# A change to a kernel

A Trainium2 kernel in raw Bass. Each change is traced through the code before it is run; then its result is given, and at the end why.

## The inputs

From the reference program:

~~~python
D_MODEL = 1024
BATCH = 1
SEQ = 256
DEPTH = 4
GRID_W = 64
CTX_LEN = 256
N_MIXERS = 3
Q_BLOCK = 128
ROPE_THETA = 10000.0
EPS = 1e-6
NEG_INF = -1e30
CONV_WIDTH = 3
N_MOD = 6
A_HEADS = 8
A_KV_HEADS = 2
A_HEAD_DIM = D_MODEL // A_HEADS
FILTER_BANDS = 16
FILTER_EMB_DIM = 1 + 2 * FILTER_BANDS
FILTER_WIDTH = 64
FILTER_SIN_FREQ = 1.0
DECAY_TARGET = 1e-2
DECAY_FAST_PCT = 0.3
DECAY_SLOW_PCT = 1.5
C_HEADS = 16
C_KV_HEADS = 2
C_HEAD_DIM = D_MODEL // C_HEADS
WINDOW = 128
D_FF = 2816
N_A = (DEPTH + 2) // 3
N_B = (DEPTH + 1) // 3
N_C = DEPTH // 3
kernel_name = "hybrid_interleaved_dit_ctx_prefix"
_drawn_inputs = setup_inputs
def setup_inputs(seed: int = 0) -> dict:
    key = jax.random.key(seed)
    ks = iter(jax.random.split(key, 40))
    def nrm(shape, scale=1.0):
        return jax.random.normal(next(ks), shape, jnp.float32) * scale
    d = D_MODEL
    a_cols = (A_HEADS + 2 * A_KV_HEADS) * A_HEAD_DIM
    c_cols = (C_HEADS + 2 * C_KV_HEADS) * C_HEAD_DIM
    return {
        'x': nrm((BATCH, SEQ, d)),
        'c': nrm((BATCH, d)),
        'ctx': nrm((BATCH, CTX_LEN, d)),
        'c_ctx': nrm((d,)),
        'mod_w': nrm((DEPTH, d, N_MOD * d), d ** -0.5),
        'mod_b': nrm((DEPTH, N_MOD * d), 0.02),
        'norm_g': 1.0 + nrm((DEPTH, 4, d), 0.05),
        'ffn_w_up': nrm((DEPTH, d, 2 * D_FF), d ** -0.5),
        'ffn_conv_w': nrm((DEPTH, CONV_WIDTH, D_FF), CONV_WIDTH ** -0.5),
        'ffn_conv_b': nrm((DEPTH, D_FF), 0.02),
        'ffn_w_down': nrm((DEPTH, D_FF, d), D_FF ** -0.5),
        'a_w_qkv': nrm((N_A, d, a_cols), d ** -0.5),
        'a_q_gain': 1.0 + nrm((N_A, A_HEAD_DIM), 0.05),
        'a_k_gain': 1.0 + nrm((N_A, A_HEAD_DIM), 0.05),
        'a_w_out': nrm((N_A, A_HEADS * A_HEAD_DIM, d), (A_HEADS * A_HEAD_DIM) ** -0.5),
        'b_w_in': nrm((N_B, d, 3 * d), d ** -0.5),
        'b_b_in': nrm((N_B, 3 * d), 0.02),
        'b_conv_w': nrm((N_B, CONV_WIDTH, 3 * d), CONV_WIDTH ** -0.5),
        'b_conv_b': nrm((N_B, 3 * d), 0.02),
        'b_f_w1': nrm((N_B, FILTER_EMB_DIM, FILTER_WIDTH), FILTER_EMB_DIM ** -0.5),
        'b_f_b1': nrm((N_B, FILTER_WIDTH), 0.1),
        'b_f_w2': nrm((N_B, FILTER_WIDTH, FILTER_WIDTH), FILTER_WIDTH ** -0.5),
        'b_f_b2': nrm((N_B, FILTER_WIDTH), 0.1),
        'b_f_w3': nrm((N_B, FILTER_WIDTH, FILTER_WIDTH), FILTER_WIDTH ** -0.5),
        'b_f_b3': nrm((N_B, FILTER_WIDTH), 0.1),
        'b_f_w4': nrm((N_B, FILTER_WIDTH, 2 * d), FILTER_WIDTH ** -0.5),
        'b_skip': nrm((N_B, d)),
        'b_w_out': nrm((N_B, d, d), d ** -0.5),
        'b_b_out': nrm((N_B, d), 0.02),
        'c_w_qkv': nrm((N_C, d, c_cols), d ** -0.5),
        'c_b_qkv': nrm((N_C, c_cols), 0.02),
        'c_sink': nrm((N_C, C_HEADS)),
        'c_w_out': nrm((N_C, C_HEADS * C_HEAD_DIM, d), (C_HEADS * C_HEAD_DIM) ** -0.5),
        'c_b_out': nrm((N_C, d), 0.02),
    }
def setup_inputs(seed=0):
    import zlib
    import numpy as np
    out = dict(_drawn_inputs(seed))
    spreads = {}
    factors = {'ffn_conv_b': 4.547,
     'a_q_gain': 4.871,
     'a_k_gain': 4.345,
     'b_b_in': 3.776,
     'b_conv_b': 4.085,
     'b_b_out': 23.629,
     'c_b_qkv': 4.864,
     'c_sink': 8.0,
     'c_b_out': 4.963}
    for name, (base, spread) in spreads.items():
        noise = np.random.default_rng([zlib.crc32(name.encode()), seed]).standard_normal(out[name].shape)
        drawn = base * np.exp(spread * noise) if base else spread * noise
        out[name] = jnp.asarray(drawn.astype(out[name].dtype))
    for name, factor in factors.items():
        out[name] = (out[name] * factor).astype(out[name].dtype)
    return out
~~~

## The kernel

This version passes the check below. Parts that the changes do not touch are left out, as marked.

~~~python
import math
from contextlib import ExitStack
import numpy as np
import concourse.bass as bass
from concourse import mybir
F32 = mybir.dt.float32
F32R = mybir.dt.float32r
ALU = mybir.AluOpType
ACT = mybir.ActivationFunctionType
AX = mybir.AxisListType
P = 128
D = 1024
KT = D // P
SEQ = 256
CTX = 256
TOK = SEQ + CTX
DEPTH = 4
GRID_W = 64
# ... lines 19 to 21 left out
TW = 256
HW = D // 2
A_HEADS, A_KV, A_DH = 8, 2, 128
C_HEADS, C_KV, C_DH = 16, 2, 64
FEMB, FW = 33, 64
NMOD = 6
MB = NMOD * D // TW
NFREQ = 2 * SEQ
KIND = [i % 3 for i in range(DEPTH)]
# ... lines 31 to 40 left out
TILES = []
# ... lines 42 to 66 left out
CH = {0: [[8, 9], [0, 1], [2, 3], [4, 5], [6, 7], [10, 11]],
# ... lines 68 to 75 left out
def constants():
    f = np.float32
    out = {}
    def rope(dh):
        axis = dh // 2
        inv = np.power(f(10000.0), -np.arange(0, axis, 2, dtype=f) / f(axis)).astype(f)
        t = np.arange(SEQ)
        ang = np.concatenate([(t // GRID_W).astype(f)[:, None] * inv[None],
                              (t % GRID_W).astype(f)[:, None] * inv[None]], axis=-1)
        half = dh // 2
        cos, sin = np.zeros((P, SEQ), f), np.zeros((P, SEQ), f)
# ... lines 87 to 96 left out
    cos, sin, rot = rope(A_DH)
    out["k_rope_a"] = np.concatenate([cos, sin, rot], axis=1)
    cos, sin, rot = rope(C_DH)
# ... lines 100 to 106 left out
    for b in range(2):
        q = b * P + np.arange(P)[:, None]
        mask[b, :, :SEQ] = np.where(np.abs(np.arange(SEQ)[None, :] - q) <= 128, 0.0, -1e30)
    out["k_rope_c"] = np.concatenate([cos, sin] + mats + [mask[0], mask[1]], axis=1)
    pick = np.zeros((P, 2), f)
# ... lines 112 to 114 left out
    out["k_ident"] = np.concatenate([np.eye(P, dtype=f), 1.0 - np.eye(P, 1, dtype=f), pick], axis=1)
    t = np.linspace(0.0, 1.0, SEQ, dtype=f)[:, None]
    omega = (f(2.0 * math.pi / SEQ) * np.arange(SEQ, dtype=f)).astype(f)
    bands = np.linspace(1e-4, 15, 16, dtype=f)
    ang = (omega[:, None] * bands[None, :]).astype(f)
# ... lines 120 to 140 stand in the diff
    with es:
        def sem(name):
            return es.enter_context(nc.semaphore(name))
        slab_words = 55200
# ... lines 145 to 154 left out
        H = place("h", [P, 4, D])
        U_AT = cur[0]
        UH = place("u_hi", [P, KT, TOK], F32R)
# ... lines 158 to 168 left out
        SQ_AT = cur[0]
        SQ = place("squares", [P, 2, TOK])
        CV = place("conv", [P, 2, TOK])
        MR = place("mod_raw", [P, 2, 2, HW])
        MA_AT = cur[0]
        MA = [place("mod_acc0", [P, 2, HW]), place("mod_acc1", [P, 2, HW], at=SQ_AT)]
# ... lines 175 to 178 left out
        SEL = place("one_hot", [P, 32 + MB - 1])
# ... lines 180 to 193 left out
        ident = ident_t[:, 0:P]
# ... lines 195 to 197 left out
        DIAG = CV[:, 1, :].rearrange("p (b t) -> p b t", b=4)
        MT = MA[0][:, 0, 0:P]
        def region(*items):
            got, at = [], M0
            for name, shape, off in items:
                at = M0 + off if off is not None else at
                n = 4 * math.prod(shape[1:])
                assert at + n <= M_END, name
                got.append(place(name, shape, at=at))
                at += n
            return got
        (TO,) = region(("gated", [P, 4, 4, TW], 0))
        (BA,) = region(("bias_attn", [P, 4, TW], 4 * 8 * TOK))
        (BH,) = region(("bias_hyena", [P, 4, TW], 4 * 16 * TOK))
        (GA,) = region(("gate_attn", [P, 2, 4, TW], 4 * 16 * TOK))
        (GH,) = region(("gate_hyena", [P, 2, 4, TW], 4 * (24 * TOK + 5 * D + 12 * P)))
        (XJ,) = region(("x_squares", [P, D], 4 * (26 * TOK + ROPE_COLS) + 16 * D + 4 * NPAR * P))
        (QK, KD, VT, RT, RC, MROW, PT, PB) = region(
            ("qkv", [P, 12, TOK], 0), ("k_dup", [P, C_KV, TOK], None), ("v_tok", [P, 4, 2 * P], None),
# ... lines 217 to 225 stand in the diff
                            ("x1v_tok", [P, 2, 2, 512], None), ("idft", [P, 4, SEQ], None))
        MG = [None] * 4
        MG += region(*((f"mod_unit{s}", [P, KT, TW], 8 * D * (s - 4)) for s in range(4, 8)))
        MG += region(*((f"mod_unit{s}", [P, KT, TW], 4 * (20 * TOK + ROPE_COLS) + 8 * D * (s - 8)) for s in range(8, 11)))
        FA = place("f_act", [P, 2, SEQ], at=SQ_AT)
# ... lines 231 to 238 left out
        modp = es.enter_context(nc.psum_tensor("modp", [P, 512], F32))
        hi2 = es.enter_context(nc.psum_tensor("hi2", [P, 2, 512], F32))
        bank = [lo4[:, 0, :], lo4[:, 1, :], lo4[:, 2, :], lo4[:, 3, :], stat[:, :], modp[:, :], hi2[:, 0, :], hi2[:, 1, :]]
        raw_in = [sem("raw_in0"), sem("raw_in1"), sem("raw_in2")]
        hi_ready, lo_ready, tile_done = sem("hi_ready"), sem("lo_ready"), sem("tile_done")
        mod_in = [sem("mod_in0"), sem("mod_in1")]
        mod_step, mod_reduced, mod_final = sem("mod_step"), sem("mod_reduced"), sem("mod_final")
        mod_rows, mod_cols = sem("mod_rows"), sem("mod_cols")
        rows_in, rows_clear, const_in, x_in, tab_in = (sem("rows_in"), sem("rows_clear"), sem("const_in"),
                                                       sem("x_in"), sem("tab_in"))
        start_in = sem("start_in")
        consts_set, par_turned, par_ready, silu_ready = (sem("consts_set"), sem("par_turned"), sem("par_ready"),
                                                         sem("silu_ready"))
        x_done, x_biased, x_sq, x_base, x_root, x_t = (sem("x_done"), sem("x_biased"), sem("x_sq"), sem("x_base"),
                                                       sem("x_root"), sem("x_t"))
        h_added, h_sq, h_rooted, diag_ready = sem("h_added"), sem("h_sq"), sem("h_rooted"), sem("diag_ready")
        u_turned, u_diff = sem("u_turned"), sem("u_diff")
        gr_turned, gr_rows, gs_out, g_in, b_in = (sem("gr_turned"), sem("gr_rows"), sem("gs_out"), sem("g_in"),
                                                  sem("b_in"))
        c_in = sem("c_in")
        uh_ready, u_ready = sem("uh_ready"), sem("u_ready")
        group_in = [None] * 4 + [sem(f"group_in{g}") for g in range(4, len(MG))]
        group_done, group_rows, group_cols = sem("group_done"), sem("group_rows"), sem("group_cols")
        tap0, tap1, conv_done, silu_done = sem("tap0"), sem("tap1"), sem("conv_done"), sem("silu_done")
        mf_ready, mh_ready, ml_ready = sem("mf_ready"), sem("mh_ready"), sem("ml_ready")
        out_stored = sem("out_stored")
        q_evac, q_sq, q_turned, q_root, q_cos, q_roped = (sem("q_evac"), sem("q_sq"), sem("q_turned"), sem("q_root"),
                                                          sem("q_cos"), sem("q_roped"))
        v_turned, v_ready = sem("v_turned"), sem("v_ready")
        s_ready, s_max, s_exp, s_norm, sink_set = (sem("s_ready"), sem("s_max"), sem("s_exp"), sem("s_norm"),
                                                   sem("sink_set"))
        p_turned, p_evac, pv_done, ao_hi, ao_lo = (sem("p_turned"), sem("p_evac"), sem("pv_done"), sem("ao_hi"),
                                                   sem("ao_lo"))
# ... lines 272 to 279 stand in the diff
        def col(name, r, n=1):
            return par[:, ROW0[name] + r:ROW0[name] + r + n]
        ATT = [i for i in range(DEPTH) if KIND[i] != 1]
        EV = {i: 12 if KIND[i] == 0 else 10 for i in ATT}
        HEADS = {i: A_HEADS if KIND[i] == 0 else C_HEADS for i in ATT}
# ... lines 285 to 288 left out
        NH = {i: len(HALVES[i]) for i in ATT}
        GROUPS = {i: HEADS[i] // STEP[i] for i in ATT}
# ... lines 291 to 297 left out
        PAIRS = []
# ... lines 299 to 301 left out
        PAIR0 = {(ph, i): q for q, (ph, i, t) in enumerate(PAIRS) if t == 0}
        def released(q):
            ph, i, t = PAIRS[q]
            if ph == "in" and KIND[i] != 1:
                return q_evac, ahead(EV, i) + sum(len(cs) for cs in CH[i][:t + 1])
            if ph == "in":
                return z_evac, 2 * t + 2
            return (conv_done, i * FM + t + 2) if t % 2 == 0 else (mf_ready, i * FM + t + 1)
# ... lines 310 to 317 left out
        def evacuated(i, r):
            c = r if KIND[i] == 0 or r < 8 else 8
            order = [x for cs in CH[i] for x in cs]
            return ahead(EV, i) + order.index(c) + 1
# ... lines 322 to 327 left out
        XN = [2 * v for v in OV]
        X0N = [sum(XN[:k]) for k in range(2 * DEPTH)]
        B0 = [2 * sum(UV[:k]) for k in range(2 * DEPTH)]
# ... lines 331 to 336 stand in the diff
            if b == XN[k] - 1:
                return tile_done, XFIRST[k] + XTILES[k] * (h + 1)
            return x_done, 2 * (X0N[k] - k) + h * (XN[k] - 1) + b + 1
# ... lines 340 to 450 left out
        def _(pe):
            mm = nc.tensor.matmul
            def reduce_mod(k):
# ... lines 454 to 461 left out
                for v in range(2):
                    at = MB - 1 - (2 * u + v)
                    for j in range(4):
                        last = mm(modp[32 * j:32 * j + 32, 0:P], SEL[:, at:at + 32], MA[u % 2][:, v, j * P:(j + 1) * P],
# ... lines 466 to 475 left out
            def unit_rows(r):
# ... lines 477 to 480 left out
                for k in range(KT):
                    j = 32 * (k % 4)
                    last = mm(modp[j:j + 32, TW:2 * TW], S2[:, 2 * k:2 * k + 32], MG[s][:, k, :], start=(k < 4), stop=(k >= 4))
                last.then_inc(group_done, 1)
                turning.append(r)
            def unit_cols():
# ... lines 487 to 490 left out
                for cc in range(2):
                    c = 2 * UNIT_COLS[r] + cc
                    last = mm(modp[:, c:c + NMOD * KT + 1:NMOD * KT], MROW[:, r % 2, cc * P:(cc + 1) * P], pick,
                              start=True, stop=True)
                last.then_inc(group_cols, 1)
            def tile(n, q, N, hi, lo, first, last, kt0=0, arrive=None, s0=0, done=True, after=None, free=()):
                nr, w = TILES[n][3], TILES[n][5]
                b0 = 2 * (q % 2)
# ... lines 499 to 527 left out
            def first_tiles(n, q, sub, widths):
                def evacuated_out(t):
# ... lines 530 to 532 left out
                    last = (0, XN[k] - 1) if t == 0 else (1, XN[k] - 1)
                    return (x_sq, x_count(k, *last)), (x_t, x_count(k, *last))
                V = UV[sub]
                for v in range(V):
                    ts = [t for t in range(2) if v * SEQ < widths[t]]
                    for t in ts:
                            late = v == 0 and V > 1 and t == 1
                            tile(n + t, q + t, (v + 1) * SEQ, UH, UL, True, True, s0=v * SEQ,
                                 free=evacuated_out(t) if v == 0 else (),
# ... lines 542 to 546 left out
            def u_turns(k, v, cs):
                pe.wait_ge(diag_ready, B0[k] + 2 * v + 2)
                for c in cs:
# ... lines 550 to 559 left out
                    for e in range(2):
                        b = 2 * v + e
                        last = mm(u_slot(v, c)[:, e * P:(e + 1) * P], H[:, b, c * P:(c + 1) * P], DIAG[:, b, :],
                                  start=True, stop=True)
                    last.then_inc(u_turned, 1)
            def x_phase(k, X, Y, arrive, free):
# ... lines 566 to 583 left out
                for t in range(2 * nt - 2):
                    n, (h, tt) = n0 + t, divmod(t, nt)
                    nr, kt = TILES[n][3], kts[tt]
# ... lines 587 to 614 left out
                for b in range(NB):
                    if nt == 2:
                        enter(1, b)
                    for x in range(2):
                        if b == 0:
                            pe.wait_ge(lo_ready, n + x + 1)
                        nr, kt = TILES[n + x][3], kts[nt - 2 + x]
# ... lines 622 to 637 left out
            for t in range(NPAR):
                last = nc.tensor.transpose(bank[6 + t // 4][:, (t % 4) * P:(t % 4 + 1) * P], PR[:, t, :], ident)
# ... lines 640 to 647 left out
            def start_turns(p, v):
# ... lines 649 to 652 left out
                for c in (2 * p, 2 * p + 1):
                    for e in range(2):
                        b = 2 * v + e
                        at = (c % 2) * SEQ + e * P
                        last = mm(start_slot(p, v)[:, at:at + P], H[:, b, c * P:(c + 1) * P], DIAG[:, b, :],
                                  start=True, stop=True)
                    last.then_inc(u_turned, 1)
            def start_part(p, n):
# ... lines 661 to 663 left out
                for k in (2 * p, 2 * p + 1):
                    if n == 0:
                        pe.wait_ge(*u_part(0, 1, k))
                    for m in range(2):
# ... lines 668 to 670 left out
                        last = mm(o, l3[:, k, c], UH[:, k, :], start=False, stop=(k == KT - 1))
# ... lines 672 to 726 left out
            def turn_v(i, j):
                pe.wait_ge(q_evac, ahead(EV, i) + EV[i])
                src = QK[:, EV[i] - VCH[i] + j, :]
                for t in range(4):
                    last = nc.tensor.transpose(o_bank(i, j)[:, t * P:(t + 1) * P], src[:, t * P:(t + 1) * P], ident)
                last.then_inc(v_turned, 1)
            def scores(i, xs):
                A, G, part = KIND[i] == 0, ahead(NH, i), HEADS[i] // 2
# ... lines 735 to 747 left out
                for b in range(subs):
                    for x in xs:
# ... lines 750 to 752 left out
                        else:
                            ps = slice(64 * (h % 2), 64 * (h % 2) + 64)
# ... lines 755 to 762 left out
            def attention(i, issued):
                G, A = ahead(NH, i), KIND[i] == 0
                KN, W = KINDS[i], STEP[i]
                part = HEADS[i] // 2
                def turn(x):
                    h, t = HALVES[i][x]
                    pe.wait_ge(s_norm, G + x + 1)
                    if x >= 2:
                        pe.wait_ge(p_evac, G + x - 1)
                    elif x == 0:
                        pe.wait_ge(*released(PAIR0["in", i] + 4))
                    p = PB[:, x % 6, :]
                    for kt in range(4 if t < 2 else 2):
                        for b in range(1 if t < 2 else 2):
                            at = kt * (1 if t < 2 else 2) + b
                            src = kt * P if t < 2 else (CTX if A else CTX + 4) * b + kt * P
                            last = nc.tensor.transpose(t_bank(i, x)[:, at * P:(at + 1) * P], p[:, src:src + P], ident)
                    last.then_inc(p_turned, 1)
                def pv(g, piece):
# ... lines 782 to 790 left out
                    for u in range(2):
                        kt = 2 + u if piece == 2 else 2 * piece + u
                        for h in heads:
# ... lines 794 to 796 left out
                            if A:
                                last = mm(o_bank(i, g)[:, s], VT[:, kt, kv * P:(kv + 1) * P], src,
                                          start=(kt == 0 or piece == 2 and u == 0), stop=(kt == 3))
                            else:
                                e = C_DH * (h % 2)
                                last = mm(o_bank(i, g)[e:e + C_DH, s], VT[:, kt, kv * C_DH:(kv + 1) * C_DH], src,
# ... lines 803 to 816 left out
            def filter_stage(t):
                if t < 3:
                    if t == 0:
                        pe.wait_ge(tab_in, TAB_AT[1])
                        pe.wait_ge(gr_rows, 2)
                        mm(bank[6][0:FW, 0:SEQ], FWT[0:FEMB, 0:FW], ZT[0:FEMB, :], start=True, stop=True).then_inc(f_mm, 1)
                    else:
                        pe.wait_ge(f_sin, t)
                        w = FW if t == 1 else 2 * FW
                        mm(bank[6][0:w, 0:SEQ], FWT[0:FW, t * FW:t * FW + w], FA[0:FW, t % 2, :], start=True,
                           stop=True).then_inc(f_mm, 1)
                elif t < 7:
                    tt, hf = divmod(t - 3, 2)
                    pe.wait_ge(f_sin, 3)
                    if t > 3:
# ... lines 832 to 882 stand in the diff
                        for j in range(4):
# ... lines 884 to 898 stand in the diff
                if KIND[i] == 1:
                    first_tiles(n0, q0, 2 * i, (TOK, TOK))
                    filter_stage(0)
                    filter_stage(1)
# ... lines 903 to 911 stand in the diff
                    issued = 0 if KIND[i] == 2 else 3 if i == 0 else 4
                    def after(k, i=i, t=0, issued=issued):
                        for j in TURN_AT[i].get(t, {}).get(k, []):
# ... lines 915 to 929 left out
                    free = lambda b, i=i: ((p_evac, ahead(NH, i) + NH[i]),) if b < 2 else ((ao_lo, ahead(GROUPS, i) + GROUPS[i] - 3 + b),)
# ... lines 931 to 938 left out
        def _(act):
# ... lines 940 to 1054 left out
            def exps(i, x):
                G, A = ahead(NH, i), KIND[i] == 0
# ... lines 1057 to 1064 left out
                if t < 2:
# ... lines 1066 to 1069 left out
                    last = f(dst, src, ACT.Exp, scale=sc, bias=sl[:, 1, 0:1], accum_out=sl[:, 2, 0:1])
                else:
                    for b in range(2):
# ... lines 1073 to 1078 left out
                        last = f(dst, src, ACT.Exp, scale=sc, bias=sl[:, 1, b:b + 1], accum_out=sl[:, 2, b:b + 1])
                last.then_inc(s_exp, 1)
            def attention_in(i):
# ... lines 1082 to 1092 left out
                def evac(t):
                    b0 = 2 * ((q0 + t) % 2)
# ... lines 1095 to 1128 left out
            def attention(i):
                G, GG = ahead(NH, i), ahead(GROUPS, i)
# ... lines 1131 to 1157 left out
            def hyena_in():
                n0, q0 = FIRST["in", 1], PAIR0["in", 1]
                for t in range(12):
                    hi(n0 + t + 2)
                    act.wait_ge(tile_done, n0 + t + 1)
                    for m in range(2):
# ... lines 1164 to 1166 left out
                        else:
                            s, isv = divmod(t - 4, 2)
                            cm = (8 + 8 * isv) + 2 * s + m
                            dst = VC[:, m, :] if isv else XV[:, 2 * s + m, :]
                        if c >= 2:
                            act.wait_ge(z_conv, c - 1)
                        f(CV[:, m, :], bank[2 * ((q0 + t) % 2) + m], ACT.Identity, bias=col("b_b_in", cm)).then_inc(z_evac, 1)
                        act.wait_ge(z_evac, c + 1)
                        f(dst, CV[:, m, :], ACT.Identity, scale=col("b_conv_w", 3 * KT + cm),
                          bias=col("b_conv_b", cm)).then_inc(z_tap, 1)
                    if t < 3:
# ... lines 1178 to 1208 stand in the diff
                    hyena_in()
                    long_conv()
                else:
                    attention_in(i)
                    attention(i)
                x_phase(2 * i)
                n0, q0 = FIRST["up", i], PAIR0["up", i]
                for s in range(FM // 2):
# ... lines 1217 to 1225 left out
                    for m in range(2):
                        c = 2 * s + m
                        act.wait_ge(conv_done, i * FM + c + 1)
                        f(CV[:, m, 0:N], CV[:, m, 0:N], ACT.Silu).then_inc(silu_done, 1)
# ... lines 1230 to 1237 left out
        def _(dve):
# ... lines 1239 to 1418 left out
            def rope(i, j):
                r = TURNS[i][j]
                g = turns_ahead(i) + j
                tmp, turned = RT[:, j % 2, 0:SEQ], bank[6 + j % 2]
# ... lines 1423 to 1449 left out
            def attention(i):
                G, GG, A = ahead(NH, i), ahead(GROUPS, i), KIND[i] == 0
# ... lines 1452 to 1516 left out
            def hyena_in():
# ... lines 1518 to 1521 left out
                for t in range(12):
                    lo(n0 + t + 2)
                    for m in range(2):
# ... lines 1525 to 1536 left out
                        if t >= 4 and isv:
                            link(ins)
                            xv = XV[:, 2 * s + m, :]
                            tt(xv, xv, dst, ALU.mult).then_inc(z_conv, 1)
                        else:
                            ins.then_inc(z_conv, 1)
                    if t < 3:
# ... lines 1544 to 1551 left out
                        link(stt(x, n, -C1, x, ALU.mult, ALU.add))
                        link(stt(x, n, -(TWO_PI - C1), x, ALU.mult, ALU.add))
                        ts(x, x, 3.1415925, -3.1415925, ALU.min, ALU.max).then_inc(f_arg, 1)
                    elif t < 7:
                        blk, hf = divmod(t - 3, 2)
                        s = slice(hf * 512, (hf + 1) * 512)
                        dve.wait_ge(f_mm, t + 1)
                        tt(HS[:, blk, s], bank[6], DC[:, blk, s], ALU.mult)
                        if blk == 0:
                            link(stt(HD[:, blk, s], bank[7], not_first, DC[:, blk, s], ALU.mult, ALU.mult))
                        else:
# ... lines 1563 to 1594 stand in the diff
                    for c in range(4):
# ... lines 1596 to 1610 stand in the diff
                    hyena_in()
                    long_conv()
                else:
                    attention_in(i)
                    attention(i)
                x_phase(2 * i)
                n0, q0 = FIRST["up", i], PAIR0["up", i]
# ... lines 1618 to 1620 left out
                for s in range(FM // 2):
# ... lines 1622 to 1624 left out
                    for m in range(2):
                        c = 2 * s + m
                        dve.wait_ge(tap0, i * FM + c + 1)
                        stt(conv[m][:, :, 1:SEQ], gates_in[m][:, :, 0:SEQ - 1], col("ffn_conv_w", 3 * i * FM + c),
                            conv[m][:, :, 1:SEQ], ALU.mult, ALU.add).then_inc(tap1, 1)
                    for m in range(2):
                        c = 2 * s + m
                        dve.wait_ge(tap1, i * FM + c + 1)
                        stt(conv[m][:, :, 0:SEQ - 1], gates_in[m][:, :, 1:SEQ], col("ffn_conv_w", (3 * i + 2) * FM + c),
                            conv[m][:, :, 0:SEQ - 1], ALU.mult, ALU.add).then_inc(conv_done, 1)
# ... lines 1635 to 1647 left out
        def _(pool):
# ... lines 1649 to 1659 left out
            def load_bias(i):
                src = a["b_b_out" if KIND[i] == 1 else "c_b_out"]
                dst = BH if KIND[i] == 1 else BA
                pool.dma_start(dst[:, :, :].rearrange("p a c -> p (a c)"), src.broadcast_to([P, D])).then_inc(b_in, 16)
# ... lines 1664 to 1669 left out
            def sinks(i):
                G = ahead(NH, i)
# ... lines 1672 to 1675 left out
                    dst = p[:, TOK:TOK + 1] if t < 2 else p[:, CTX:CTX + CTX + 5:CTX + 4]
                    src = sinkn[:, h:h + 1] if t < 2 else sinkn[:, h:h + 1].broadcast_to([P, 2])
                    nc.gpsimd.tensor_copy(dst, src).then_inc(sink_set, 1)
            def long_conv():
# ... lines 1680 to 1693 stand in the diff
                    for c in range(4):
                        pool.wait_ge(c_skip, 4 * w + c + 1)
                        tt(XV[:, 4 * hf + c, s], XV[:, 4 * hf + c, s], X0[:, 4 * hf + c, s], ALU.mult).then_inc(c_gated, 1)
                    for c in range(4):
                        pool.wait_ge(c_hi, 4 * w + c + 1)
                        tt(UL[:, 4 * hf + c, s], XV[:, 4 * hf + c, s], UH[:, 4 * hf + c, s].bitcast(F32),
                           ALU.subtract).then_inc(c_lo, 1)
# ... lines 1701 to 1711 left out
            def load_filter():
                pool.wait_ge(tile_done, FIRST["in", 1])
                for dst, src in ((ZT[0:FEMB, :], a["k_zt"]), (FWT[0:FEMB, 0:FW], a["b_f_w1"][0]),
# ... lines 1715 to 1720 left out
                                 (W4[0:FW, :], a["b_f_w4"][0, :, 0:D]), (W4[FW:2 * FW, :], a["b_f_w4"][0, :, D:2 * D]),
                                 (DC[:, :, :], a["k_decay"].rearrange("(b p) d -> p b d", p=P)),
                                 (DF[:, :, :], a["k_dft"].rearrange("(b p) d -> p b d", p=P))):
                    pool.dma_start(dst, src).then_inc(tab_in, 16)
            for i in range(DEPTH):
                N = NL[i]
                if i > 0:
                    load_tables(i)
                if KIND[i] == 1:
                    load_filter()
# ... lines 1731 to 1737 stand in the diff
                        sinks(i)
                        pool.wait_ge(s_ready, ahead(NH, i) + NH[i])
                        load_bias(i)
                    pool.wait_ge(gr_rows, i + 1)
                    pool.wait_ge(q_roped, turns_ahead(i) + 10)
                load_gates(2 * i)
                for c in range(FM):
                    pool.wait_ge(mh_ready, i * FM + c + 1)
                    tt(ML[:, c, 0:N], CV[:, c % 2, 0:N], MH[:, c, 0:N].bitcast(F32), ALU.subtract).then_inc(ml_ready, 1)
# ... lines 1747 to 1751 left out
        src = a[name]
# ... lines 1753 to 1788 left out
~~~

## The check

Each version is built for the chip and then run in the instruction-level simulator with its race detector on. The run must end, and the outputs must be finite and agree with the reference within bounds. A version can fail by a data race, a semaphore race, a deadlock, NaN or inf, wrong values, a read of memory that it has not written, or a refusal by the build. The simulator fills memory that was never written with NaN and refuses most reads of bytes that still belong to an earlier tile.

## Change 1, to the kernel above

~~~diff
--- before.py
+++ after.py
@@ -120,21 +120,14 @@
     z = np.concatenate([t, np.cos(ang), -np.sin(ang)], axis=-1).astype(f)
     out["k_zt"] = np.ascontiguousarray(z.T)
     rates = np.abs(np.linspace(math.log(1e-2) / 0.3, math.log(1e-2) / 1.5, D, dtype=f))
-    out["k_decay"] = np.exp(-t * rates[None, :]).astype(f)
-    s = np.arange(SEQ, dtype=np.float64)[:, None]
-    fr = np.arange(SEQ, dtype=np.float64)[None, :]
-    th = 2 * np.pi * ((s * fr) % NFREQ) / NFREQ
-    re, im = np.cos(th), -np.sin(th)
-    nyq = np.cos(np.pi * s)
-    imn = np.concatenate([nyq, im[:, 1:]], axis=1)
-    ren = np.concatenate([nyq, re[:, 1:P]], axis=1)
-    out["k_dft"] = np.concatenate([re, imn, ren, im[:, :P]], axis=1).astype(f)
-    w = np.full((SEQ, 1), 2.0 / NFREQ)
-    w[0] = 1.0 / NFREQ
-    inv_re = w * np.cos(th.T)
-    inv_im = -2.0 / NFREQ * np.sin(th.T)
-    inv_im[0] = 1.0 / NFREQ * np.cos(np.pi * np.arange(SEQ))
-    out["k_idft"] = np.concatenate([inv_re, inv_im], axis=0).astype(f)
+    by_parity = np.concatenate([np.arange(0, SEQ, 2), np.arange(1, SEQ, 2)])
+    out["k_decay"] = np.exp(-t * rates[None, :]).astype(f)[by_parity]
+    pos = np.arange(SEQ, dtype=np.float64)[:, None]
+    th = 2 * np.pi * ((pos * (2 * np.arange(SEQ)[None, :] + 1)) % (2 * NFREQ)) / (2 * NFREQ)
+    out["k_dft"] = np.concatenate([np.cos(th[:, :P]), -np.sin(th[:, :P])], axis=1)[by_parity].astype(f)
+    order = np.concatenate([np.arange(P), SEQ - 1 - np.arange(P)])
+    ang = th.T[order]
+    out["k_idft"] = (2.0 / NFREQ * np.concatenate([np.cos(ang), -np.sin(ang)], axis=0)).astype(f)
     return out
 def build(nc, a, out):
     es = ExitStack()
@@ -217,9 +210,9 @@
             ("rope_tmp", [P, 2, TOK], None), ("rope_tab", [P, ROPE_COLS], None), ("mod_rows", [P, 2, TW], None),
             ("probs_t", [P, 4, 3, TOK], 4 * (20 * TOK + ROPE_COLS)), ("probs", [P, 6, TOK + 8], None))
         (PR,) = region(("par_rows", [P, NPAR, P], 4 * (26 * TOK + ROPE_COLS) + 16 * D))
-        (X0, XV, BF, DF, HS, HD, DC, W4, FWT, FBI) = region(
-            ("x0", [P, KT, TOK], 0), ("x1v", [P, KT, TOK], None), ("filter_spec", [P, 5, D], None),
-            ("dft", [P, 2, 6 * P], None), ("h_sum", [P, 2, D], None), ("h_diff", [P, 2, D], None),
+        (X0, XV, BF, XS, DF, HS, HD, DC, W4, FWT, FBI) = region(
+            ("x0", [P, KT, TOK], 0), ("x1v", [P, KT, TOK], None), ("filter_spec", [P, 4, D], None),
+            ("data_spec", [P, 4, 512], None), ("dft", [P, 2, 2 * P], None), ("h_sum", [P, 2, D], None), ("h_diff", [P, 2, D], None),
             ("decay", [P, 2, D], None), ("f_w4", [P, D], None), ("f_w", [P, 4 * FW], None), ("f_b", [P, 3], None))
         (ZT,) = region(("f_in", [P, SEQ], 4 * 16 * TOK))
         YS, VX, IF = region(("y_spec", [P, 2, 4, 512], 4 * (16 * TOK + 5 * D + 12 * P)),
@@ -272,8 +265,9 @@
         z_evac, z_tap, z_conv = sem("z_evac"), sem("z_tap"), sem("z_conv")
         f_mm, f_arg, f_sin, f_h, f_spec, f_sev = (sem("f_mm"), sem("f_arg"), sem("f_sin"), sem("f_h"), sem("f_spec"),
                                                   sem("f_sev"))
-        c_turned, c_vt_act, c_vt_dve, c_fwd, c_prod, c_y = (sem("c_turned"), sem("c_vt_act"), sem("c_vt_dve"),
-                                                            sem("c_fwd"), sem("c_prod"), sem("c_y"))
+        f_odd, c_odd = sem("f_odd"), sem("c_odd")
+        c_turned, c_vt, c_fwd, c_fly, c_prod, c_y = (sem("c_turned"), sem("c_vt"), sem("c_fwd"), sem("c_fly"),
+                                                     sem("c_prod"), sem("c_y"))
         c_inv, c_skip, c_gated, c_hi, c_lo = sem("c_inv"), sem("c_skip"), sem("c_gated"), sem("c_hi"), sem("c_lo")
         dve_chain = sem("dve_chain")
         NL = [TOK if i < DEPTH - 1 else SEQ for i in range(DEPTH)]
@@ -331,6 +325,10 @@
         GATES_AT = [16 * sum(OV[:k + 1]) for k in range(2 * DEPTH)]
         XTILES = [2 if k % 2 == 0 else 6 for k in range(2 * DEPTH)]
         XFIRST = [FIRST["down" if k % 2 else "out", k // 2] for k in range(2 * DEPTH)]
+        def f_bank(w, j):
+            return bank[j + 4 if w == 0 else j]
+        def spectrum(w, j):
+            return XS[:, j, :] if w % 2 == 0 else (SQ, CV)[j // 2][:, j % 2, :]
         def x_bank(h, b):
             return bank[b if h == 0 else (4, 6, 7, 3)[b]]
         def x_ready(k, h, b):
@@ -832,51 +830,51 @@
                         pe.wait_ge(f_h, t - 3)
                     for d in range(2):
                         ps = slice(FW * d, FW * d + FW)
-                        last = mm(bank[6 + d], FA[ps, 1, tt * P:(tt + 1) * P], W4[ps, hf * 512:(hf + 1) * 512],
+                        last = mm(bank[6 + d], FA[ps, 1, tt:SEQ:2], W4[ps, hf * 512:(hf + 1) * 512],
                                   start=True, stop=True)
                     last.then_inc(f_mm, 1)
                 else:
-                    pe.wait_ge(f_h, 4)
-                    for x in range(2 * (t - 7), 2 * (t - 7) + 2):
-                        j, hf = divmod(x, 2)
-                        if x >= 2:
-                            pe.wait_ge(f_sev, x - 1)
-                        src = HD if j in (2, 3) else HS
-                        blk = (0, 1, 5, 3, 4)[j]
-                        for kt in range(2):
-                            last = mm(bank[6 + x % 2], DF[:, kt, blk * P:(blk + 1) * P], src[:, kt, hf * 512:(hf + 1) * 512],
-                                      start=(kt == 0), stop=(kt == 1))
+                    for pair in ((0, 1), (2,), (3,), (), ())[t - 7]:
+                        hf, im = divmod(pair, 2)
+                        pe.wait_ge(f_h, 4)
+                        if pair >= 2:
+                            pe.wait_ge(f_sev, 2 * pair - 2)
+                        for e in range(2):
+                            last = mm(bank[(4 if pair == 1 else 6) + e], DF[:, e, im * P:(im + 1) * P],
+                                      (HD if im else HS)[:, e, hf * 512:(hf + 1) * 512], start=True, stop=True)
                         last.then_inc(f_spec, 1)
+            def turn_x1v(w):
+                hf, st = divmod(w, 2)
+                pe.wait_ge(z_conv, 2 * KT if hf == 0 else 3 * KT)
+                if w == 0:
+                    pe.wait_ge(f_sev, 4)
+                else:
+                    pe.wait_ge(c_vt, 2 * w)
+                if w == 1:
+                    pe.wait_ge(c_fly, 2)
+                for e in range(2):
+                    for c in range(4):
+                        last = nc.tensor.transpose(bank[4 + e][:, c * P:(c + 1) * P],
+                                                   XV[:, 4 * hf + c, st * SEQ + e:(st + 1) * SEQ:2], ident)
+                    last.then_inc(c_turned, 1)
+            def forward(w, im):
+                pe.wait_ge(c_vt, 2 * w + 2)
+                if w == 0 and im:
+                    pe.wait_ge(f_sev, 8)
+                if w == 1 and not im:
+                    pe.wait_ge(*released(PAIR0["in", 1] + 12))
+                if w == 1 and im:
+                    pe.wait_ge(z_evac, 3 * KT)
+                if w >= 2:
+                    pe.wait_ge(c_fly, 4 * w - 2 + 2 * im)
+                for e in range(2):
+                    last = mm(f_bank(w, 2 * im + e), DF[:, e, im * P:(im + 1) * P], VX[:, w % 2, e, :], start=True, stop=True)
+                last.then_inc(c_fwd, 1)
             def long_conv():
-                def turn(w):
-                    hf, st = divmod(w, 2)
-                    if w == 0:
-                        pe.wait_ge(z_conv, 3 * KT)
-                    else:
-                        pe.wait_ge(c_vt_act, w)
-                        pe.wait_ge(c_vt_dve, w)
-                    for tt in range(2):
-                        for c in range(4):
-                            last = nc.tensor.transpose(bank[4 + tt][:, c * P:(c + 1) * P],
-                                                       XV[:, 4 * hf + c, st * SEQ + tt * P:st * SEQ + (tt + 1) * P], ident)
-                    last.then_inc(c_turned, 1)
-                def forward(w):
-                    pe.wait_ge(c_vt_act, w + 1)
-                    pe.wait_ge(c_vt_dve, w + 1)
-                    if w == 0:
-                        pe.wait_ge(*released(PAIR0["in", 1] + 11))
-                    else:
-                        pe.wait_ge(c_prod, 8 * w)
-                    for j in range(4):
-                        for tt in range(2):
-                            last = mm(bank[j], DF[:, tt, j * P:(j + 1) * P], VX[:, w % 2, tt, :],
-                                      start=(tt == 0), stop=(tt == 1))
-                    last.then_inc(c_fwd, 1)
                 def inverse(w):
                     pe.wait_ge(c_y, 4 * (w + 1))
                     if w == 0:
                         pe.wait_ge(tab_in, TAB_AT[1] + 16)
-                        pe.wait_ge(f_sev, 10)
                     else:
                         pe.wait_ge(c_skip, 4 * w)
                     for c in range(4):
@@ -884,15 +882,18 @@
                             last = mm(bank[6 + c // 2][:, (c % 2) * SEQ:(c % 2 + 1) * SEQ], YS[:, w % 2, j, c * P:(c + 1) * P],
                                       IF[:, j, :], start=(j == 0), stop=(j == 3))
                     last.then_inc(c_inv, 1)
-                turn(0)
-                forward(0)
-                turn(1)
-                for w in range(4):
-                    if w < 3:
-                        forward(w + 1)
-                    inverse(w)
-                    if w < 2:
-                        turn(w + 2)
+                def spectra(w):
+                    forward(w, 0)
+                    forward(w, 1)
+                spectra(1)
+                inverse(0)
+                turn_x1v(2)
+                spectra(2)
+                turn_x1v(3)
+                inverse(1)
+                spectra(3)
+                inverse(2)
+                inverse(3)
             for i in range(DEPTH):
                 N = NL[i]
                 n0, q0 = FIRST["in", i], PAIR0["in", i]
@@ -903,9 +904,16 @@
                     for t in range(2, 12):
                         tile(n0 + t, q0 + t, TOK, UH, UL, True, True)
                         filter_stage(t)
+                        if t == 8:
+                            turn_x1v(0)
+                        if t == 9:
+                            forward(0, 0)
+                        if t == 10:
+                            forward(0, 1)
+                            turn_x1v(1)
                     long_conv()
                     arrive = lambda k: pe.wait_ge(c_lo, 8 * (k // 4 + 1))
-                    free = lambda b: ((c_prod, 32),)
+                    free = lambda b: ((c_fly, 16),)
                 else:
                     if i > 0:
                         first_tiles(n0, q0, 2 * i, (N, TOK))
@@ -1178,31 +1186,41 @@
                         act.wait_ge(f_arg, t + 1)
                         w = FW if t < 2 else 2 * FW
                         f(FA[0:w, (t + 1) % 2, :], FT[0:w, 0, :], ACT.Sin).then_inc(f_sin, 1)
-                    elif t >= 7:
-                        for x in range(2 * (t - 7), 2 * (t - 7) + 2):
-                            j, hf = divmod(x, 2)
-                            act.wait_ge(f_spec, x + 1)
-                            f(BF[:, j, hf * 512:(hf + 1) * 512], bank[6 + x % 2], ACT.Copy).then_inc(f_sev, 1)
+                    for pair in {7: (0, 1), 8: (2,), 9: (3,)}.get(t, ()):
+                        hf, im = divmod(pair, 2)
+                        act.wait_ge(f_spec, pair + 1)
+                        f(BF[:, 2 * im + 1, hf * 512:(hf + 1) * 512], bank[(4 if pair == 1 else 6) + 1], ACT.Copy).then_inc(f_odd, 1)
+                    if t in (9, 10):
+                        odd_part(0, t - 9)
+                    if t in (8, 10):
+                        turned((t - 8) // 2)
+            def odd_part(w, im):
+                act.wait_ge(c_fwd, 2 * w + im + 1)
+                if w >= 2:
+                    act.wait_ge(c_y, 4 * (w - 1))
+                f(spectrum(w, 2 * im + 1), f_bank(w, 2 * im + 1), ACT.Copy).then_inc(c_odd, 1)
+            def turned(w):
+                for e in range(2):
+                    act.wait_ge(c_turned, 2 * w + e + 1)
+                    if w >= 2:
+                        act.wait_ge(c_fwd, 2 * w - 2)
+                    f(VX[:, w % 2, e, :], bank[4 + e], ACT.Copy).then_inc(c_vt, 1)
             def long_conv():
-                def vt(w):
-                    act.wait_ge(c_turned, w + 1)
-                    if w >= 2:
-                        act.wait_ge(c_fwd, w - 1)
-                    f(VX[:, w % 2, 0, :], bank[4], ACT.Copy).then_inc(c_vt_act, 1)
                 def part(w):
                     hf, st = divmod(w, 2)
                     for c in range(4):
                         act.wait_ge(c_gated, 4 * w + c + 1)
                         f(UH[:, 4 * hf + c, st * SEQ:(st + 1) * SEQ], XV[:, 4 * hf + c, st * SEQ:(st + 1) * SEQ],
                           ACT.Copy).then_inc(c_hi, 1)
-                vt(0)
-                vt(1)
-                for w in range(4):
-                    if w < 2:
-                        part(w)
-                        vt(w + 2)
-                    else:
-                        part(w)
+                for w in range(1, 4):
+                    odd_part(w, 0)
+                    odd_part(w, 1)
+                    if w < 3:
+                        turned(w + 1)
+                    if w == 2:
+                        part(0)
+                for w in range(1, 4):
+                    part(w)
             for i in range(DEPTH):
                 N = NL[i]
                 if KIND[i] == 1:
@@ -1563,32 +1581,40 @@
                             link(tt(HD[:, blk, s], bank[7], DC[:, blk, s], ALU.mult))
                         link(tt(HS[:, blk, s], HS[:, blk, s], HD[:, blk, s], ALU.add))
                         stt(HD[:, blk, s], HD[:, blk, s], -2.0, HS[:, blk, s], ALU.mult, ALU.add).then_inc(f_h, 1)
+                    for pair in {7: (0, 1), 8: (2,), 9: (3,)}.get(t, ()):
+                        hf, im = divmod(pair, 2)
+                        s = slice(hf * 512, (hf + 1) * 512)
+                        b0 = 4 if pair == 1 else 6
+                        dve.wait_ge(f_odd, pair + 1)
+                        even, odd = bank[b0], BF[:, 2 * im + 1, s]
+                        tt(BF[:, 2 * im, s], even, odd, ALU.add).then_inc(f_sev, 1)
+                        dve.wait_ge(f_sev, 2 * pair + 1)
+                        tt(odd, *((odd, even) if im else (even, odd)), ALU.subtract).then_inc(f_sev, 1)
+                    if t == 9:
+                        butterflies(0, 0)
+                    if t == 10:
+                        butterflies(0, 1)
+                        products(0)
+            def butterflies(w, im):
+                dve.wait_ge(c_odd, 2 * w + im + 1)
+                even, odd = f_bank(w, 2 * im), spectrum(w, 2 * im + 1)
+                tt(spectrum(w, 2 * im), even, odd, ALU.add).then_inc(c_fly, 1)
+                dve.wait_ge(c_fly, 4 * w + 2 * im + 1)
+                tt(odd, *((odd, even) if im else (even, odd)), ALU.subtract).then_inc(c_fly, 1)
+            def products(w):
+                hf, st = divmod(w, 2)
+                s = slice(hf * 512, (hf + 1) * 512)
+                if w >= 2:
+                    dve.wait_ge(c_inv, w - 1)
+                for b in range(2):
+                    re, im = spectrum(w, b), spectrum(w, 2 + b)
+                    dve.wait_ge(c_fly, 4 * w + 3 + b)
+                    tt(YS[:, w % 2, b, :], re, BF[:, b, s], ALU.mult).then_inc(c_prod, 1)
+                    tt(YS[:, w % 2, 2 + b, :], re, BF[:, 2 + b, s], ALU.mult).then_inc(c_prod, 1)
+                    dve.wait_ge(c_prod, 8 * w + 4 * b + 2)
+                    tt(re, im, BF[:, 2 + b, s], ALU.mult).then_inc(c_prod, 1)
+                    tt(im, im, BF[:, b, s], ALU.mult).then_inc(c_prod, 1)
             def long_conv():
-                def vt(w):
-                    dve.wait_ge(c_turned, w + 1)
-                    if w >= 2:
-                        dve.wait_ge(c_fwd, w - 1)
-                    nc.vector.tensor_copy(VX[:, w % 2, 1, :], bank[5]).then_inc(c_vt_dve, 1)
-                def products(w):
-                    hf, st = divmod(w, 2)
-                    s = slice(hf * 512, (hf + 1) * 512)
-                    dve.wait_ge(c_fwd, w + 1)
-                    if w == 0:
-                        dve.wait_ge(f_sev, 10)
-                    if w >= 2:
-                        dve.wait_ge(c_inv, w - 1)
-                    tmp = [SQ[:, 0, :], SQ[:, 1, :], CV[:, 0, :], CV[:, 1, :]]
-                    for b in range(2):
-                        re, im, re2 = BF[:, b, s], BF[:, 2 + b, s], BF[:, 4 if b == 0 else 1, s]
-                        ar, ai = bank[b], bank[2 + b]
-                        tt(YS[:, w % 2, b, :], ar, re, ALU.mult).then_inc(c_prod, 1)
-                        if w > 0:
-                            dve.wait_ge(c_y, 4 * (w - 1) + 2 * b + 1)
-                        tt(tmp[2 * b], ai, im, ALU.mult).then_inc(c_prod, 1)
-                        tt(YS[:, w % 2, 2 + b, :], ar, im, ALU.mult).then_inc(c_prod, 1)
-                        if w > 0:
-                            dve.wait_ge(c_y, 4 * (w - 1) + 2 * b + 2)
-                        tt(tmp[2 * b + 1], ai, re2, ALU.mult).then_inc(c_prod, 1)
                 def skip(w):
                     hf, st = divmod(w, 2)
                     dve.wait_ge(c_inv, w + 1)
@@ -1596,15 +1622,12 @@
                         x = XV[:, 4 * hf + c, st * SEQ:(st + 1) * SEQ]
                         stt(x, x, col("b_skip", 4 * hf + c), bank[6 + c // 2][:, (c % 2) * SEQ:(c % 2 + 1) * SEQ],
                             ALU.mult, ALU.add).then_inc(c_skip, 1)
-                vt(0)
-                products(0)
-                vt(1)
                 for w in range(4):
                     if w < 3:
+                        butterflies(w + 1, 0)
+                        butterflies(w + 1, 1)
                         products(w + 1)
                     skip(w)
-                    if w < 2:
-                        vt(w + 2)
             for i in range(DEPTH):
                 N = NL[i]
                 if KIND[i] == 1:
@@ -1680,14 +1703,11 @@
                 pool.wait_ge(f_h, 4)
                 pool.dma_start(IF[:, :, :], a["k_idft"].rearrange("(j p) t -> p j t", p=P)).then_inc(tab_in, 16)
                 def y(w):
-                    tmp = [SQ[:, 0, :], SQ[:, 1, :], CV[:, 0, :], CV[:, 1, :]]
                     for b in range(2):
-                        pool.wait_ge(c_prod, 8 * w + 4 * b + 2)
-                        y = YS[:, w % 2, b, :]
-                        tt(y, y, tmp[2 * b], ALU.subtract).then_inc(c_y, 1)
+                        pool.wait_ge(c_prod, 8 * w + 4 * b + 3)
+                        tt(YS[:, w % 2, b, :], YS[:, w % 2, b, :], spectrum(w, b), ALU.subtract).then_inc(c_y, 1)
                         pool.wait_ge(c_prod, 8 * w + 4 * b + 4)
-                        y = YS[:, w % 2, 2 + b, :]
-                        tt(y, y, tmp[2 * b + 1], ALU.add).then_inc(c_y, 1)
+                        tt(YS[:, w % 2, 2 + b, :], YS[:, w % 2, 2 + b, :], spectrum(w, 2 + b), ALU.add).then_inc(c_y, 1)
                 def gate(w):
                     hf, st = divmod(w, 2)
                     s = slice(st * SEQ, (st + 1) * SEQ)
@@ -1731,7 +1751,7 @@
                     long_conv()
                     pool.wait_ge(c_prod, 32)
                     load_bias(i)
-                    pool.wait_ge(c_fwd, 4)
+                    pool.wait_ge(c_fwd, 8)
                 else:
                     attention_in(i)
                     if KIND[i] == 2:
~~~

### Trace

1. Hunks in order.
- Constants: `k_decay` and `k_dft` rows are ordered by parity, `k_dft` is 256 wide, and `k_idft` uses half-odd frequencies.
- Region: `BF` goes from 5 to 4 rows, `XS` [P,4,512] is added, and `DF` shrinks to [P,2,256].
- Semaphores: `f_odd`, `c_odd`, `c_vt` and `c_fly` are added; `c_vt_act` and `c_vt_dve` go.
- Helpers: `f_bank` gives banks 4-7 for w=0 and 0-3 otherwise. `spectrum` gives XS for even w and SQ/CV for odd w.
- PE: strided `FA`, four spectrum pairs, `turn_x1v`, `forward(w, im)`, a new order in `long_conv`, and early calls at t=8, 9, 10.
- ACT: `odd_part` and `turned`. DVE: `butterflies` and `products` outside `long_conv`.
- Pool: `y` uses `spectrum`, and the final wait becomes `c_fwd` 8.

2. Arithmetic. The angle is θ = 2π·pos·(k+1/2)/512. Bin 255-k has angle π·pos - θ, so its cosine is (-1)^pos cosθ and its -sin is (-1)^pos sinθ. With E and O the even and odd sums, the second block is E-O for re and O-E for im. The code writes `(odd, even) if im else (even, odd)` with subtract, which agrees. `order` puts SEQ-1-j second, matching rows 1 and 3 of YS. Lags -255 to 510 do not alias onto 0 to 255 modulo 512, so the sign of the wrap never appears. Values are sound.

3. Parity of the filter. `FA[ps, 1, tt:SEQ:2]` gives 128 positions of parity tt, and DC block tt holds the same ones. Position 0 is still block 0, partition 0, where `not_first` acts. For st=1, e=1 the XV slice is 257:512:2, which is 128 columns and in bounds.

4. Space. BF+XS+DF is 4096+2048+512 = 6656 words, and before it was 5120+1536 = 6656. Later offsets do not move, including `y_spec` at 16·TOK+5·D+12·P. That start is exactly the end of DF, because BF starts at 16·TOK. YS replaces the memory of HS and HD, as before. But YS is now written by `products(0)` at t=10: are HS and HD still being read? Their last readers are the pair 3 matmuls. DVE has waited `f_odd` 4, which follows `f_spec` 4, before it reaches `products(0)`. VX lies farther on, over DC by the region order; its first write follows `c_turned`, hence PE's wait on `f_sev` 4 and so `f_h` 4. Closed as far as DC goes.

5. Banks 6 and 7 in the pairs. Pair 0 uses 6/7, pair 1 uses 4/5, and pairs 2 and 3 both use 6/7. The wait is `pe.wait_ge(f_sev, 2 * pair - 2)`. Pair 2 waits for 2, so pair 0 is drained. Pair 3 waits for 4, which covers pairs 0 and 1 only, while pair 2 posts 5 and 6. Does something else order it? Between them PE passes `turn_x1v(0)` (z_conv 16, f_sev 4) and tile 9. Tile 9's visible needs are the hi/lo of n0+9, made at t=7, and the release of an earlier pair, `z_evac`, posted ahead of ACT's pair 2 work. The printed lines give no ordering edge, though a whole tile of matmuls separates them in time. Part of `tile` is left out (lines 499 to 527). This stands as a possible PSUM race.

6. First-window banks. `turn_x1v(0)` writes banks 4/5 after `f_sev` 4, so pair 1 is drained. `forward(0, 0)` rewrites them after `c_vt` 2. `forward(0, 1)` uses 6/7 after `f_sev` 8. `turn_x1v(1)` waits `c_fly` 2, and those butterflies have then read both banks' content. Closed.

7. `long_conv` on PE begins with `spectra(1)`, so `forward(1, 0)` runs first. Its waits are `pe.wait_ge(c_vt, 4)`, fed by `turned(1)` at t=10, and then:
`if w == 1 and not im: pe.wait_ge(*released(PAIR0["in", 1] + 12))`.
What does this resolve to? The hyena input phase has `first_tiles` for t=0, 1 and `for t in range(2, 12)`, so its pairs have t=0 to 11 and occupy `PAIR0["in", 1]` +0 to +11. The removed line used +11, giving `z_evac, 2 * t + 2` = 24, the last one. Index +12 is past that phase.

8. The entry at +12. The lines filling PAIRS are left out, but `released` has only "in" branches and one final return, and `PAIR0["up", i]` names the other phase. The pair after ("in", 1, 11) is therefore ("up", 1, 0). `released` then takes `t % 2 == 0` and returns `conv_done, i * FM + t + 2`. With FM = 2816/128 = 22 this is 24.

9. Who raises `conv_done` to 24? Layer 0 contributes FM = 22. The next increments are in DVE's up loop of layer 1, after `hyena_in()`, `long_conv()` and `x_phase(2 * i)`. That loop waits for `tap0`, which comes from ACT evacuating up tiles made by PE. PE issues those only after its own `long_conv`, and it is stopped inside `forward(1, 0)`. A PE wait holds back everything behind it on that queue.

10. The other engines at that point. ACT waits in `odd_part(1, 0)` for `c_fwd` 3, which stays at 2. DVE waits in `butterflies(1, 0)` for `c_odd` 3. Pool can finish y(0), but its gating needs `c_skip`, which needs `inverse(0)`, queued behind the stuck wait. Nothing advances, and no other engine increments `conv_done`. The cycle does not depend on timing.

11. Remaining places, briefly. Even windows after 0: `odd_part(2, ·)` waits `c_y` 4, so XS is free. `odd_part(1, 1)` writes CV[:, 1] after `c_fwd` 4, whose PE wait is `z_evac` 24; the last DVE read for `z_conv` 24 is not visibly covered by it. That instruction is never reached. Pool's final `c_fwd` 8 matches two increments for each of four windows. In `products`, `re` is overwritten only after `c_prod` 8w+4b+2, and Pool reads it after +3. Both close.

12. Weighing. The wait on `conv_done` 24 in `forward(1, 0)` is a certain stop on every schedule. The pair 3 wait of step 5 leaves banks 6/7 unordered and comes earlier in program order, but a tile of matmuls and hidden lines stand between, so it is only possible. The forecast is that the run hangs in layer 1's long convolution, with a race report as the alternative.

Verdict before the run: it deadlocks (chance of passing: 3 in 100).

### Result

The version failed with a data race.

~~~text
PsumBankConflict: PSUM bank conflict (core 0): PE WRITE(hi2) and the earlier DVE READ(hi2) both use PSUM bank 6, partitions 0-31, and nothing orders them: the earlier instruction is DVE instruction #731 and engine PE is only synchronized with DVE instructions through #724.
Prior Instruction I-16603 : DVE TensorTensor wait:S[f_sev]>=5 out=[dt.float32@filter_spec_100_set+1536:[[4096, 128], [1, 512]]] in=[dt.float32@hi2_set:[[1024, 128], [1, 512]], dt.float32@filter_spec_100_set+1536:[[4096, 128], [1, 512]]] op=AluOpType.subtract  update:S[f_sev]++1
Current Instruction I-4740 :  PE Matmult wait:S[f_sev]>=4 out=[dt.float32@hi2_set:[[1024, 128], [1, 512]]] in=[dt.float32@h_diff_104_set+512:[[2048, 128], [1, 512]], dt.float32@dft_102_set+128:[[512, 128], [1, 128]]] start_tensor_calc=True stop_tensor_calc=True tile_size=(128, 128) tile_position=(0, 0) 
~~~

## Trying a fix

Step 5 found it: the PE Matmult waiting `f_sev` >= 4 is pair 3 on bank 6; DVE #731 is pair 2's subtract, posting `f_sev` 6. Waiting for `2 * pair` covers it. Also mended: step 8's +12 wait and step 11's uncovered CV read.

~~~diff
--- before.py
+++ after.py
@@ -839,5 +839,5 @@
                         pe.wait_ge(f_h, 4)
                         if pair >= 2:
-                            pe.wait_ge(f_sev, 2 * pair - 2)
+                            pe.wait_ge(f_sev, 2 * pair)
                         for e in range(2):
                             last = mm(bank[(4 if pair == 1 else 6) + e], DF[:, e, im * P:(im + 1) * P],
@@ -863,7 +863,8 @@
                     pe.wait_ge(f_sev, 8)
                 if w == 1 and not im:
-                    pe.wait_ge(*released(PAIR0["in", 1] + 12))
+                    pe.wait_ge(*released(PAIR0["in", 1] + 11))
                 if w == 1 and im:
                     pe.wait_ge(z_evac, 3 * KT)
+                    pe.wait_ge(z_conv, 3 * KT)
                 if w >= 2:
                     pe.wait_ge(c_fly, 4 * w - 2 + 2 * im)
~~~

Pair 3 now waits for `f_sev` 6, posted by DVE at t=8 without needing later PE work. Index +11 asks for `z_evac` 24 instead of the unreachable `conv_done` 24, and `z_conv` 24 orders the last DVE reads of CV before `odd_part(1, 1)`. Both counts are met by t=11. The remaining risk is the later windows, never yet run, and the in-place products on DVE; passing is likelier than not. Chance of passing: 77 in 100.

The patched version passed the check.

The run confirms that the three edits, in two hunks, together pass; none was run alone, and the patched version was not run on a chip. The `f_sev` edit cures the reported fault. Pair 2 now waits for 4 where its banks need 2, so it is also ordered after pair 1's add and subtract, which read other banks. Index +11 also holds `forward(1, 0)` for the last evacuation. The try's "unreachable" and its "uncovered CV read" both rest on left-out lines.

## Why change 1 failed

A quadrant of a PSUM bank that another engine has read may be rewritten only when the write is ordered after the last of those reads, for instance by a wait that counts the read's post or by a chain of such waits. The Trainium skill's PSUM page adds that a TensorE write and a VectorE read in one bank and quadrant at the same time raise `PSUM_COLLISION` and can return wrong data. On a chip, pair 3's matmul could collide with pair 2's read, or overwrite what it has yet to read, if DVE falls that far behind.

Before the change each `x` used bank `6 + x % 2` and one ACT copy posted once, so `f_sev` >= `x - 1` covered the bank's last user, `x - 2`. After the change `2 * pair - 2` still counts the posts through `pair - 2`, but pair 1 alone moved to banks 4 and 5, so the last user of pair 3's banks is pair 2.

The trace in hindsight. Step 5 reached the exact fault. The error is in step 12, which called it "only possible" and put the hang first. The check asks for an ordering edge, not for an overlap in time, and pair 3 is issued by `filter_stage(9)`, before `long_conv` reaches `forward(1, 0)`. The race is therefore met first, and the matmuls in between were no reason to discount it.

The hang in steps 7 to 10 was never met in a run. The printed arithmetic supports it as a likely later fault, since +12 leaves the hyena phase; that the next entry is ("up", 1, 0) rests on left-out lines.

Step 11 noted that ACT's write of `CV[:, 1, :]` is not visibly ordered after DVE's last convolution reads, then dropped it as unreached. No run shows whether the check would have reported that race.

To carry over. When several stages share PSUM banks, above all through an index that is not a plain alternation, list for each stage the previous user of its banks and the count at which that user's last read posts. Rank a missing edge by where it falls in issue order, not by how much work happens to lie between.
